# A change to a kernel

A Trainium2 kernel in Tile for eight cores. Each change is traced through the code before it is run; then its result is given, and at the end why.

## The inputs

From the reference program:

~~~python
D_MODEL = 2048
BATCH = 1
SEQ = 256
DEPTH = 1
GDN_HEADS = 8
GDN_DK = 128
GDN_DV = 128
GDN_CONV = 5
GDN_CHUNK = 64
DIFF_HEADS = 8
DIFF_DH = 64
DIFF_DV = 2 * DIFF_DH
Q_BLOCK = 128
N_GROUPS = 4
EXPERTS_PER_GROUP = 8
N_EXPERTS = N_GROUPS * EXPERTS_PER_GROUP
TOP_K = 2
D_EXPERT = 512
MOE_TOKEN_BLOCK = 1024
EPS = 1e-6
GDN_QK = GDN_HEADS * GDN_DK
GDN_V = GDN_HEADS * GDN_DV
DIFF_QK = DIFF_HEADS * 2 * DIFF_DH
DIFF_V = DIFF_HEADS * DIFF_DV
SPLITS = [GDN_QK, GDN_QK, GDN_V, GDN_V, 2 * GDN_HEADS, 2 * GDN_HEADS,
          DIFF_QK, DIFF_QK, DIFF_V, D_MODEL, D_MODEL]
D_IN = sum(SPLITS)
kernel_name = "hybrid_gdn_diffattn_hiermoe_encoder"
F32 = jnp.float32
_drawn_inputs = setup_float32
def setup_float32(seed: int = 0) -> dict:
    key = jax.random.key(0)
    ks = jax.random.split(key, 24)
    nrm = lambda k, shape, scale: jax.random.normal(k, shape, F32) * scale
    gain = lambda k, shape: 1.0 + 0.01 * jax.random.normal(k, shape, F32)
    dt = jnp.exp(jax.random.uniform(ks[5], (DEPTH, 2, GDN_HEADS), F32, math.log(1e-3), math.log(1e-1)))
    return {
        "x": nrm(ks[0], (BATCH, SEQ, D_MODEL), 1.0),
        "g_mix": gain(ks[1], (DEPTH, D_MODEL)),
        "w_in": nrm(ks[2], (DEPTH, D_MODEL, D_IN), D_MODEL ** -0.5),
        "conv_w": nrm(ks[3], (DEPTH, GDN_CONV, 2 * GDN_QK + GDN_V), GDN_CONV ** -0.5),
        "a_log": jnp.log(jax.random.uniform(ks[4], (DEPTH, 2, GDN_HEADS), F32, 1.0, 16.0)),
        "dt_bias": dt + jnp.log(-jnp.expm1(-dt)),
        "gdn_norm_w": gain(ks[6], (DEPTH, GDN_DV)),
        "diff_lambda": nrm(ks[7], (DEPTH, 4, DIFF_DH), 0.1),
        "diff_norm_w": gain(ks[8], (DEPTH, DIFF_DV)),
        "w_branch_a": nrm(ks[9], (DEPTH, GDN_V, D_MODEL), GDN_V ** -0.5),
        "w_branch_d": nrm(ks[10], (DEPTH, DIFF_V, D_MODEL), DIFF_V ** -0.5),
        "w_out": nrm(ks[11], (DEPTH, D_MODEL, D_MODEL), D_MODEL ** -0.5),
        "g_ffn": gain(ks[12], (DEPTH, D_MODEL)),
        "w_group": nrm(ks[13], (DEPTH, D_MODEL, N_GROUPS), D_MODEL ** -0.5),
        "b_group": nrm(ks[14], (DEPTH, N_GROUPS), 0.01),
        "w_router": nrm(ks[15], (DEPTH, D_MODEL, N_EXPERTS), D_MODEL ** -0.5),
        "b_router": nrm(ks[16], (DEPTH, N_EXPERTS), 0.01),
        "w_exp_gate": nrm(ks[17], (DEPTH, N_EXPERTS, D_MODEL, D_EXPERT), D_MODEL ** -0.5),
        "w_exp_up": nrm(ks[18], (DEPTH, N_EXPERTS, D_MODEL, D_EXPERT), D_MODEL ** -0.5),
        "w_exp_down": nrm(ks[19], (DEPTH, N_EXPERTS, D_EXPERT, D_MODEL), D_EXPERT ** -0.5),
        "g_final": gain(ks[20], (D_MODEL,)),
    }
def setup_float32(seed=0):
    import zlib
    import numpy as np
    out = dict(_drawn_inputs(seed))
    spreads = {}
    factors = {'g_mix': 2.763,
     'gdn_norm_w': 3.866,
     'diff_norm_w': 5.784,
     'g_ffn': 3.082,
     'b_group': 3.436,
     'b_router': 3.916,
     'g_final': 5.763}
    for name, (base, spread) in spreads.items():
        noise = np.random.default_rng([zlib.crc32(name.encode()), seed]).standard_normal(out[name].shape)
        drawn = base * np.exp(spread * noise) if base else spread * noise
        out[name] = __import__('jax').numpy.asarray(drawn.astype(out[name].dtype))
    for name, factor in factors.items():
        out[name] = (out[name] * factor).astype(out[name].dtype)
    return out
def setup_inputs():
    return {k: jnp.asarray(v).astype(jnp.bfloat16) for k, v in setup_float32(0).items()}
~~~

## The kernel

This version passes the check below. Parts that the changes do not touch are left out, as marked.

~~~python
import math
import numpy as np
import concourse.bass as bass
import concourse.tile as tile
from concourse import mybir
F32 = mybir.dt.float32
BF = mybir.dt.bfloat16
FH = mybir.dt.float16
AF = mybir.ActivationFunctionType
OP = mybir.AluOpType
AX = mybir.AxisListType
EPS = 1e-6
T = 64
AXES = ("core_a", "core_b", "hbm")
GROUPS = [list(range(8))]
def input_shard_spec():
    return {
        "a_log": (None, None, AXES),
        "dt_bias": (None, None, AXES),
        "w_branch_a": (None, None, AXES),
        "w_branch_d": (None, None, AXES),
        "w_out": (None, None, AXES),
# ... lines 23 to 47 left out
def kernel(tc, ins, outs):
# ... lines 49 to 52 left out
    NC_ = carr.shape[1]
    core = np.zeros((8, 10), np.float32)
    for c in range(8):
        core[c, c] = 1.0
        core[c, 8] = 2.0 ** (-(c + 1))
# ... lines 58 to 64 left out
    from contextlib import ExitStack
    es = ExitStack()
    P = es.enter_context(tc.sbuf_pool(name="pers", bufs=1))
    BIG = es.enter_context(tc.sbuf_pool(name="big", bufs=1))
    PS = es.enter_context(tc.psum_pool(name="ps", bufs=4))
    def mm(out, lhsT, rhs, start=True, stop=True, **k):
        return nc.tensor.matmul(out, lhsT=lhsT, rhs=rhs, start=start, stop=stop, **k)
    V, S, G = nc.vector, nc.scalar, nc.gpsimd
    n_ = [0]
    def ps(tag, shape, dt=F32):
        n_[0] += 1
        return PS.tile(shape, dt, name=f"ps{n_[0]}", tag=tag)
    def big(name, shape, dt, off):
        return BIG.tile(shape, dt, name=name, offset=off)
    class Arena:
        def __init__(self, lo, hi):
            self.o, self.hi = lo, hi
        def __call__(self, name, shape, dt):
            n = mybir.dt.size(dt)
            for a in shape[1:]:
                n *= a
            n = (n + 31) // 32 * 32
            assert self.o + n <= self.hi, (name, self.o + n - self.hi)
            t = big(name, shape, dt, self.o)
            self.o += n
            return t
    S1, R2, R3, R4, R5, RA = 0, 13312, 62464, 111616, 144384, 151552
    AEND = RA + 16384
    wq = {}
    for n, o in (("k", 0), ("q", 4096), ("v", 8192), ("qd", R2), ("kd", R2 + 4096), ("vd", R2 + 8192), ("z", R2 + 12288)):
        wq[n] = big("w_" + n, [128, 16, 128], BF, o)
    wab = big("w_ab", [128, 16, 32], BF, 12288)
    wq["ga"] = big("w_ga", [128, 16, 256], BF, R2 + 16384)
    wq["gd"] = big("w_gd", [128, 16, 256], BF, R2 + 24576)
    xh = big("xh", [128, 16, 256], FH, R2 + 32768)
    xl = big("xl", [128, 16, 256], FH, R2 + 40960)
    x_sb = big("x_sb", [128, 2, 2048], BF, R3)
    x32 = big("x32", [128, 16, 256], F32, R3 + 8192)
    E = Arena(R3 + 24576, R4)
    W = Arena(R4, R5)
    X5 = Arena(R5, R5 + 3456)
    XW = Arena(R5 + 3456, RA)
    wba = big("wba", [128, 8, 256], BF, RA)
    wbd = big("wbd", [128, 8, 256], BF, RA + 4096)
    wo = big("wo", [128, 16, 256], BF, RA + 8192)
    w_in = ins["w_in"]
    chain = []
    DEPTH = [3]
    def wdma(out, in_):
        d = nc.sync.dma_start(out=out, in_=in_)
        if len(chain) >= DEPTH[0]:
            tc.add_manual_dep(
                d.ins, chain[-DEPTH[0]].ins.name,
                mybir.DependencyInfo(mybir.DependencyClass.Sync, mybir.DependencyReason.DATA),
                reason="throttle")
        chain.append(d)
        return d
    kc = P.tile([128, NC_], BF, name="kc")
    corev = P.tile([128, 10], BF, name="corev")
    gmix = P.tile([128, 16], BF, name="gmix")
    gffn = P.tile([128, 16], BF, name="gffn")
    gffo = P.tile([2, 128], BF, name="gffo")
    cwr = P.tile([5, 3, 128], BF, name="cwr")
    alog = P.tile([128, 2], BF, name="alog")
    dtb = P.tile([128, 2], BF, name="dtb")
    gnw = P.tile([128, 1], BF, name="gnw")
    dnw = P.tile([128, 1], BF, name="dnw")
    dlam = P.tile([128, 4, 64], BF, name="dlam")
    wrt = P.tile([128, 2, 36], BF, name="wrt")
    brt = P.tile([128, 36], BF, name="brt")
    xown = P.tile([128, 2, 256], BF, name="xown")
    gown = P.tile([128, 4, 64], BF, name="gown")
    xr = ins["x"][0].rearrange("(t p) d -> p t d", p=128)
    nc.sync.dma_start(out=x_sb[:, 0], in_=xr[:, 0])
    nc.sync.dma_start(out=x_sb[:, 1], in_=xr[:, 1])
    pid = nc.sync.partition_id()
    nc.scalar.dma_start(out=kc[:, 0:128], in_=cdram[:, 0:128])
    nc.scalar.dma_start(out=gmix[:], in_=ins["g_mix"][0].rearrange("(p k) -> p k", k=16))
    wr_ = w_in[0].rearrange("(p k) c -> p k c", k=16)
    offs = {"q": 0, "k": 1024, "v": 2048, "z": 3072, "qd": 4128, "kd": 5152, "vd": 6176}
    def load_head(n):
        wdma(wq[n][:], w_in[0, :, bass.ds(pid * 128 + offs[n], 128)].rearrange("(p k) c -> p k c", k=16))
    load_head("k")
    nc.sync.dma_start(out=kc[:, 128:], in_=cdram[:, 128:])
    wdma(wab[:], wr_[:, :, 4096:4128])
    Y = nc.sync
    Y.dma_start(out=corev[:], in_=core_d[bass.ds(pid, 1), :].broadcast_to([128, 10]))
    Y.dma_start(out=cwr[:], in_=ins["conv_w"][0].rearrange("k (s c) -> k s c", s=3)[:, :, bass.ds(pid * 128, 128)])
    load_head("q")
    Y.dma_start(out=alog[:], in_=ins["a_log"][0, :, 0].partition_broadcast(128))
    Y.dma_start(out=dtb[:], in_=ins["dt_bias"][0, :, 0].partition_broadcast(128))
    load_head("v")
    load_head("qd")
    Y.dma_start(out=gnw[:], in_=ins["gdn_norm_w"][0].rearrange("(p o) -> p o", o=1))
    Y.dma_start(out=dnw[:], in_=ins["diff_norm_w"][0].rearrange("(p o) -> p o", o=1))
    load_head("kd")
    Y.dma_start(out=dlam[:], in_=ins["diff_lambda"][0].partition_broadcast(128))
    load_head("vd")
    Y.dma_start(out=xown[:], in_=ins["x"][0, :, bass.ds(pid * 256, 256)].rearrange("(t p) d -> p t d", p=128))
    load_head("z")
    Y.dma_start(out=wrt[:, :, 4:36], in_=ins["w_router"][0].rearrange("(b p) c -> p b c", p=128))
    Y.dma_start(out=wrt[:, :, 0:4], in_=ins["w_group"][0].rearrange("(b p) c -> p b c", p=128))
    for n, base in (("ga", 7200), ("gd", 9248)):
        for h in range(2):
            wdma(wq[n][64 * h:64 * h + 64], w_in[0, 1024 * h:1024 * h + 1024, bass.ds(pid * 256 + base, 256)].rearrange("(p k) c -> p k c", k=16))
    Y.dma_start(out=gffo[:], in_=ins["g_ffn"][0, bass.ds(pid * 256, 256)].rearrange("(b p) -> b p", b=2))
    Y.dma_start(out=gffn[:], in_=ins["g_ffn"][0].rearrange("(p k) -> p k", k=16))
    wdma(wbd[:], ins["w_branch_d"][0].rearrange("(h p) c -> p h c", p=128))
    Y.dma_start(out=brt[:, 4:36], in_=ins["b_router"][0].partition_broadcast(128))
    Y.dma_start(out=brt[:, 0:4], in_=ins["b_group"][0].partition_broadcast(128))
    wdma(wba[:], ins["w_branch_a"][0].rearrange("(h p) c -> p h c", p=128))
    Y.dma_start(out=gown[:], in_=ins["g_final"][:].rearrange("(j c) -> j c", j=4)[:, bass.ds(pid * 64, 64)].partition_broadcast(128))
    wdma(wo[:, 0:8], ins["w_out"][0, 0:1024].rearrange("(h p) c -> p h c", p=128))
    wdma(wo[:, 8:16], ins["w_out"][0, 1024:2048].rearrange("(h p) c -> p h c", p=128))
    pg_ = nc.gpsimd.partition_id()
    gmix32 = P.tile([128, 16], F32, name="gmix32")
    gff32 = P.tile([128, 16], F32, name="gff32")
    def K(n):
        a, w = cw_at[n]
        return kc[:, a:a + w]
    ident = K("ident")
    identh = P.tile([128, 128], FH, name="identh")
    ident32 = P.tile([128, 128], F32, name="ident32")
    ones32 = P.tile([128, 128], F32, name="ones32")
    onesh = P.tile([128, 128], FH, name="onesh")
    u32 = [P.tile([128, 128], F32, name=f"u32{d}") for d in range(2)]
    ush = P.tile([128, 128], FH, name="ush")
    mhalf = P.tile([128, 8], F32, name="mhalf")
    iotam = P.tile([128, 128], FH, name="iotam")
    V.memset(ones32[:], 1.0)
    V.memset(onesh[:], 1.0)
    V.memset(mhalf[:], -0.5)
    RB1 = P.tile([128, 4096], FH, name="rb1")
    RB2 = P.tile([128, 4, 1056], FH, name="rb2")
    XA = P.tile([128, 4160], FH, name="xa")
    x1all = XA[:, 0:4096].rearrange("p (t r c) -> p t r c", t=2, r=8)
    rrt = P.tile([128, 8, 74], F32, name="rrt")
    r_ya = RB1[:, 0:2048].rearrange("p (r f) -> p r f", r=8)
    r_yd = RB1[:, 2048:4096].rearrange("p (r f) -> p r f", r=8)
    rb2f = RB2[:].rearrange("p a b -> p (a b)")
    r_m = rb2f[:, 0:4096].rearrange("p (r f) -> p r f", r=8)
    rs_r = [RB1[:, j * 1024:(j + 1) * 1024].rearrange("p (r f) -> p r f", r=8) for j in range(4)]
    fr = [RB2[:, j, 0:(1056 if j == 3 else 1024)].rearrange("p (r f) -> p r f", r=8) for j in range(4)]
    cc = es.enter_context(tc.collective(replica_groups=GROUPS, sems=15,
                                        shared_outs=[RB1[:], RB2[:], XA[:], rrt[:]]))
    csem = [0]
    def ag(dst, src, pat="R p f -> S p R f"):
        sm = cc.sems[csem[0]]
        csem[0] += 1
        inc = cc.remote_dma_broadcast_einops(dst, src, remote_sem=sm, repeat=pat)
        cc.wait_inc(sm, inc, acquire=[dst])
    def a2a(dst, src):
        sm = cc.sems[csem[0]]
        csem[0] += 1
        inc = cc.remote_dma_broadcast_einops(dst, src, remote_sem=sm, rearrange="R p S f -> S p R f")
        cc.wait_inc(sm, inc, acquire=[dst])
    ew = {}
    ew_off = {"g0": R3, "g1": R3 + 16384, "u0": R3 + 32768, "u1": R2, "g2": R2 + 16384, "g3": R2 + 32768,
              "u2": R4, "u3": R4 + 16384}
    def load_e(n):
        e = int(n[1])
        ew[n] = big("e" + n, [128, 16, 512], BF, ew_off[n])
        src = ins["w_exp_gate" if n[0] == "g" else "w_exp_up"][0, e].rearrange("(p k) c -> p k c", k=16)
        for h in range(4):
            wdma(ew[n][:, 4 * h:4 * h + 4], src[:, 4 * h:4 * h + 4])
    from collections import deque
    ET_ = mybir.EngineType
    ms = tc.manual_schedule(engines={ET_.PE, ET_.DVE, ET_.Activation, ET_.Pool})
    ms.__enter__()
    ss = P.tile([128, 2], F32, name="ss")
    rstd = P.tile([128, 2], F32, name="rstd")
    junk = big("junk", [128, 2048], BF, R2 + 40960)
    V.tensor_copy(ident32[:], ident)
    V.tensor_copy(identh[:], ident)
    V.tensor_copy(gmix32[:], gmix[:])
    pts = [ps("a", [128, 4, 256], BF) for _ in range(4)]
    for t in range(2):
        S.activation(junk[:], x_sb[:, t], AF.Square, accum_out=ss[:, t:t + 1])
        for k in range(16):
            nc.tensor.transpose(pts[k // 4][:, k % 4, t * 128:(t + 1) * 128], x_sb[:, t, k::16], ident)
    def evac_x(k4):
        sl = slice(4 * k4, 4 * k4 + 4)
        V.tensor_tensor(out=xh[:, sl], in0=pts[k4][:], in1=gmix[:, sl].unsqueeze(2).broadcast_to([128, 4, 256]), op=OP.mult)
        for kk in range(4):
            k = 4 * k4 + kk
            S.activation(x32[:, k], pts[k4][:, kk], AF.Copy, scale=gmix32[:, k:k + 1])
    evac_x(0)
    V.tensor_scalar(out=ss[:], in0=ss[:], scalar1=1.0 / 2048, scalar2=EPS, op0=OP.mult, op1=OP.add)
    G.tensor_tensor(out=rstd[:], in0=ss[:], in1=mhalf[:, 0:2], op=OP.pow)
    evac_x(1)
    evac_x(2)
    diag = E("diag", [128, 2, 128], F32)
    for t in range(2):
        V.tensor_scalar(out=diag[:, t], in0=ident32[:], scalar1=rstd[:, t:t + 1], scalar2=None, op0=OP.mult)
    evac_x(3)
    class Proj:
        def __init__(self, n, tag="a", c=None):
            self.n, self.tag, self.c, self.p = n, tag, c, None
        def mms(self, k0, k1, src=None, start=False, stop=False):
            if self.p is None:
                self.p = ps(self.tag, [128, 256])
            w = wq[self.n][:] if self.c is None else wq[self.n][:, :, self.c * 128:(self.c + 1) * 128]
            x_ = xh if src is None else src
            for k in range(k0, k1):
                mm(self.p[:], w[:, k], x_[:, k], start=(start and k == 0), stop=(stop and k == 15))
        def hi(self, stop=True):
            self.mms(0, 16, start=True, stop=stop)
            return self.p
    def xl_ops(k0, k1):
        for k in range(k0, k1):
            G.tensor_tensor(out=xl[:, k], in0=x32[:, k], in1=xh[:, k], op=OP.subtract)
    pk = Proj("k", "b")
    pk.mms(0, 12, start=True)
    rrow = P.tile([128, 256], F32, name="rrow")
    prr = ps("b", [128, 256])
    for t in range(2):
        mm(prr[:, t * 128:(t + 1) * 128], ones32[:], diag[:, t])
    V.tensor_copy(rrow[:], prr[:])
    pk.mms(12, 16, stop=True)
    cwt = P.tile([128, 3, 5], F32, name="cwt")
    pc = ps("b", [128, 3, 8], BF)
    for s in range(3):
        nc.tensor.transpose(pc[:, s, 0:5], cwr[:, s], ident[0:5, 0:5])
    V.tensor_copy(cwt[:], pc[:, :, 0:5])
    pads, accs, s2 = {}, {}, {}
    cvi = {"k": 1, "q": 0, "v": 2}
    def conv_pad(n, p_):
        pad = E("pad_" + n, [128, 260], F32)
        G.memset(pad[:, 0:2], 0.0)
        G.memset(pad[:, 258:260], 0.0)
        V.tensor_tensor(out=pad[:, 2:258], in0=p_[:], in1=rrow[:], op=OP.mult)
        pads[n] = pad
    def conv_tap(n, j):
        si = cvi[n]
        pad = pads[n]
        if j == 0:
            accs[n] = E("acc_" + n, [128, 256], F32)
            V.tensor_scalar(out=accs[n][:], in0=pad[:, 0:256], scalar1=cwt[:, si, 0:1], scalar2=None, op0=OP.mult)
        else:
            V.scalar_tensor_tensor(out=accs[n][:], in0=pad[:, j:j + 256], scalar=cwt[:, si, j:j + 1], in1=accs[n][:], op0=OP.mult, op1=OP.add)
    ths = {}
    def conv_tanh(n):
        ths[n] = E("th_" + n, [128, 256], F32)
        S.activation(ths[n][:], accs[n][:], AF.Tanh, scale=0.5)
    def conv_out(n):
        sv = W("s2_" + n, [128, 256], F32)
        V.scalar_tensor_tensor(out=sv[:], in0=ths[n][:], scalar=1.0, in1=accs[n][:], op0=OP.add, op1=OP.mult)
        s2[n] = sv
    nrm = {}
    def norm_a(n, scale):
        norm_s(n)
        norm_p(n, scale)
    sqs = {}
    def norm_s(n):
        sqs[n] = E("sq_" + n, [128, 256], F32)
        S.activation(sqs[n][:], s2[n][:], AF.Square)
    def norm_p(n, scale):
        sq = sqs[n]
        pn = ps("b", [128, 2])
        for t in range(2):
            mm(pn[:, t:t + 1], sq[:, t * 128:(t + 1) * 128], ones32[:, 0:1])
        rn = W("rn_" + n, [128, 2], F32)
        V.tensor_scalar(out=rn[:], in0=pn[:], scalar1=1.0 / scale, scalar2=4 * EPS / scale, op0=OP.mult, op1=OP.add)
        G.tensor_tensor(out=rn[:], in0=rn[:], in1=mhalf[:, 0:2], op=OP.pow)
        nrm[n] = rn
    def norm_b(n):
        rn = nrm[n]
        dgs = E("dgs_" + n, [128, 2, 128], F32)
        pr = ps("b", [128, 256])
        for t in range(2):
            V.tensor_scalar(out=dgs[:, t], in0=ident32[:], scalar1=rn[:, t:t + 1], scalar2=None, op0=OP.mult)
            mm(pr[:, t * 128:(t + 1) * 128], ones32[:], dgs[:, t])
        nrm[n] = pr
    def norm_c(n):
        o_ = W("nT_" + n, [128, 2, 128], FH)
        V.tensor_tensor(out=o_[:].rearrange("p t c -> p (t c)"), in0=nrm[n][:], in1=s2[n][:], op=OP.mult)
        return o_
# ... lines 342 to 353 left out
    V.tensor_tensor(out=abm[:], in0=pab[:].rearrange("p t (s h) -> p t s h", h=8),
                    in1=corev[:, 0:8].unsqueeze(1).unsqueeze(1).broadcast_to([128, 2, 4, 8]), op=OP.mult)
    conv_tap("k", 3)
    ab = W("ab", [128, 2, 4], F32)
    V.tensor_reduce(out=ab[:], in_=abm[:], axis=AX.X, op=OP.add)
# ... lines 359 to 365 left out
        V.scalar_tensor_tensor(out=apre[:, t::2], in0=ab[:, t, 0:2], scalar=rstd[:, t:t + 1], in1=dtf[:], op0=OP.mult, op1=OP.add)
    for t in range(2):
        V.tensor_scalar(out=bpre[:, t::2], in0=ab[:, t, 2:4], scalar1=rstd[:, t:t + 1], scalar2=None, op0=OP.mult)
    nmask = {}
    for nm, src, a1, o1, a2, o2 in (("f", "uf", -1e30, OP.mult, None, None), ("b", "ub", -1e30, OP.mult, None, None),
                                    ("Tf", "uf", -1.0, OP.add, 1e30, OP.mult), ("Tb", "ub", -1.0, OP.add, 1e30, OP.mult)):
        nmask[nm] = P.tile([128, 128], BF, name="nm" + nm)
# ... lines 373 to 377 left out
    for b, hi_ in ((16, "bd32"), (32, "bd64"), (64, None)):
        mneg[b] = P.tile([128, 128], BF, name=f"mneg{b}")
# ... lines 380 to 398 left out
    V.tensor_scalar(out=beta[:], in0=beta[:], scalar1=0.5, scalar2=0.5, op0=OP.mult, op1=OP.add)
    conv_pad("q", pq.p)
    norm_b("k")
    V.scalar_tensor_tensor(out=sp[:], in0=apre[:], scalar=0.0, in1=sp[:], op0=OP.max, op1=OP.add)
    g = W("g", [128, 4], F32)
    for d in range(2):
        V.tensor_scalar(out=g[:, 2 * d:2 * d + 2], in0=sp[:, 2 * d:2 * d + 2], scalar1=ea[:, d:d + 1], scalar2=-1.0, op0=OP.mult, op1=OP.mult)
# ... lines 406 to 426 left out
    ET = [W(f"ET{d}", [128, 2, 128], F32) for d in range(2)]
    EE = [W(f"EE{d}", [128, 2, 128], F32) for d in range(2)]
# ... lines 429 to 434 left out
    L, LT = [], []
# ... lines 436 to 448 left out
    def bc2(a):
        return a.unsqueeze(1).broadcast_to([128, 2, 128])
# ... lines 451 to 454 left out
    def qt():
        cnt[0] += 1
        return big(f"gmt{cnt[0]}", [128, 2, 128], FH, GM0 + 512 * (cnt[0] % 16))
    MA = Arena(S1, S1 + 6144)
# ... lines 459 to 468 left out
    def fill(n=1):
        for _ in range(n):
            if fills:
                fills.popleft()()
    def decay_T():
        for d in range(2):
            for t in range(2):
                i = d * 2 + t
                V.scalar_tensor_tensor(out=ET[d][:, t], in0=pgr[:, i], scalar=gc[:, i:i + 1], in1=nmask["Tf" if d == 0 else "Tb"][:],
                                       op0=OP.subtract, op1=OP.add)
            S.activation(ET[d][:], ET[d][:], AF.Exp)
    def small_cols():
        S.activation(egc[:], gc[:, 0:4], AF.Exp)
        V.tensor_tensor(out=ekl[:], in0=gc[:, 4:8], in1=gc[:, 0:4], op=OP.subtract)
        S.activation(ekl[:], ekl[:], AF.Exp)
        V.tensor_tensor(out=be[:], in0=beta[:], in1=egc[:], op=OP.mult)
        V.tensor_scalar(out=bh[:], in0=beta[:], scalar1=0.5, scalar2=None, op0=OP.mult)
    def k_tok():
        pkt = ps("a", [128, 2, 128], FH)
        for t in range(2):
            nc.tensor.transpose(pkt[:, t], kT[:, t], identh[:])
        for t in range(2):
            V.tensor_scalar(out=ktl[:, t], in0=pkt[:, t], scalar1=ekl[:, 3 * t:3 * t + 1], scalar2=None, op0=OP.mult)
    def v_tok():
        pvt = ps("a", [128, 2, 128])
        for t in range(2):
            nc.tensor.transpose(pvt[:, t], s2["v"][:, t * 128:(t + 1) * 128], ident32[:])
        for t in range(2):
            for d in range(2):
                i = d * 2 + t
                S.activation(bv[:, i], pvt[:, t], AF.Copy, scale=bh[:, i:i + 1])
    def q_at():
        pqk = ps("a", [128, 2, 128])
        for t in range(2):
            mm(pqk[:, t], kT[:, t], nT["q"][:, t])
        for d in range(2):
            V.tensor_tensor(out=at[d][:], in0=pqk[:], in1=ET[d][:], op=OP.mult)
# ... lines 506 to 508 left out
    def qk_evac(n, p):
        t_ = W("s_" + n, [128, 256], F32)
        V.scalar_tensor_tensor(out=t_[:], in0=p.p[:], scalar=64.0 ** -0.5 if n == "qd" else 1.0, in1=rrow[:], op0=OP.mult, op1=OP.mult)
        qk[n] = t_
    def vd_mms(t, h):
        if pvd[0] is None:
            pvd[0] = ps("a", [128, 2, 128])
        for k in range(8 * h, 8 * h + 8):
            mm(pvd[0][:, t], xh[:, k, t * 128:(t + 1) * 128], wq["vd"][:, k], start=(k == 0), stop=(k == 15))
    def vd_evac():
        for t in range(2):
            S.activation(vd[:, t], pvd[0][:, t], AF.Copy, scale=rstd[:, t:t + 1])
    def conv_fill(n, j0, j1):
        for j in range(j0, j1):
            conv_tap(n, j)
    def set_q():
        nT["q"] = norm_c("q")
# ... lines 526 to 539 left out
    nlam = P.tile([128, 1], F32, name="nlam")
    dg = W("dg", [128, 1], F32)
    bias = [XW(f"bias{i}", [128, 256], BF) for i in range(2)]
    def lam_part():
        lp = W("lp", [128, 2, 64], F32)
        V.tensor_tensor(out=lp[:], in0=dlam[:, 0::2], in1=dlam[:, 1::2], op=OP.mult)
        lsum = W("lsum", [128, 2], F32)
        V.tensor_reduce(out=lsum[:], in_=lp[:], axis=AX.X, op=OP.add)
        S.activation(lsum[:], lsum[:], AF.Exp)
        V.scalar_tensor_tensor(out=nlam[:], in0=lsum[:, 1:2], scalar=-lam_init, in1=lsum[:, 0:1], op0=OP.add, op1=OP.subtract)
        V.tensor_scalar(out=dg[:], in0=dnw[:], scalar1=(1.0 - lam_init) * 0.5, scalar2=None, op0=OP.mult)
        slope = corev[:, 8:9]
        o0 = cw_at["dist"][0]
        for i in range(2):
            G.tensor_scalar(out=bias[i][:], in0=kc[:, o0 + 128 - 128 * i:o0 + 384 - 128 * i], scalar1=slope, scalar2=None, op0=OP.mult)
# ... lines 555 to 558 left out
    def df_s(i, m):
        p_ = ps("b", [128, 256])
        mm(p_[:], qk["qd"][64 * m:64 * m + 64, i * 128:(i + 1) * 128], qk["kd"][64 * m:64 * m + 64, :], start=True, stop=False)
        mm(p_[:], ident, bias[i][:], start=False, stop=True)
        mx = W(f"mx{i}{m}", [128, 1], F32)
        V.tensor_reduce(out=mx[:], in_=p_[:], axis=AX.X, op=OP.max, negate=True)
        if (i,) not in dfs:
            if not DEs:
                DEs.append(Arena(DE0, DE0 + 4096))
            dfs[i,] = DEs[0](f"sc{i}", [128, 2, 256], FH)
        S.activation(dfs[i,][:, m], p_[:], AF.Exp, bias=mx[:], accum_out=sums[:, i, m:m + 1])
    def df_p(i):
        V.reciprocal(sums[:, i], sums[:, i])
        V.tensor_tensor(out=sums[:, i, 1:2], in0=sums[:, i, 1:2], in1=nlam[:], op=OP.mult)
    def df_t(i):
        pt = ps("b", [128, 2, 2, 128], FH)
        for m in range(2):
            for kt in range(2):
                nc.tensor.transpose(pt[:, m, kt], dfs[i,][:, m, kt * 128:(kt + 1) * 128], identh[:])
        pdT = DEs[0](f"pdT{i}", [128, 2, 2, 128], FH)
        S.copy(pdT[:], pt[:])
        dfs[i] = pdT
    ond = W("ond", [128, 2, 128], F32)
    def df_o(i):
        po_ = ps("b", [128, 2, 128])
        for m in range(2):
            for kt in range(2):
                mm(po_[:, m], dfs[i][:, m, kt], vd[:, kt], start=(kt == 0), stop=(kt == 1))
        t_ = W(f"od0{i}", [128, 128], F32)
        S.activation(t_[:], po_[:, 0], AF.Copy, scale=sums[:, i, 0:1])
        V.scalar_tensor_tensor(out=ond[:, i], in0=po_[:, 1], scalar=sums[:, i, 1:2], in1=t_[:], op0=OP.mult, op1=OP.add)
# ... lines 590 to 593 left out
    def df_n():
        for t in range(2):
            S.activation(junk2[:], ond[:, t], AF.Square, accum_out=dss[:, t:t + 1])
        V.tensor_scalar(out=dss[:], in0=dss[:], scalar1=1.0 / 128, scalar2=EPS, op0=OP.mult, op1=OP.add)
        G.tensor_tensor(out=dss[:], in0=dss[:], in1=mhalf[:, 0:2], op=OP.pow)
    def df_y():
        for t in range(2):
            V.tensor_scalar(out=ond[:, t], in0=ond[:, t], scalar1=dss[:, t:t + 1], scalar2=None, op0=OP.mult)
        pt = ps("b", [128, 2, 128])
        for t in range(2):
            nc.tensor.transpose(pt[:, t], ond[:, t], ident32[:])
        V.tensor_scalar(out=ydT[:], in0=pt[:].rearrange("p t c -> p (t c)"), scalar1=dg[:], scalar2=None, op0=OP.mult)
    zz = W("zz", [128, 256], F32)
    zt = XW("zt", [128, 256], F32)
    def z_a():
        V.tensor_tensor(out=zz[:], in0=pz_.p[:], in1=rrow[:], op=OP.mult)
        S.activation(zt[:], zz[:], AF.Tanh, scale=0.5)
    def z_b():
        V.scalar_tensor_tensor(out=zz[:], in0=zt[:], scalar=1.0, in1=zz[:], op0=OP.add, op1=OP.mult)
        V.tensor_scalar(out=zz[:], in0=zz[:], scalar1=gnw[:], scalar2=0.25, op0=OP.mult, op1=OP.mult)
    tg = {}
    pgt = {}
    def gate(n, b, k0, k1):
        if k0 == 0:
            pgt[n, b] = Proj(n, "a", b)
        pgt[n, b].mms(k0, k1, start=True, stop=True)
        if k1 == 16:
            t_ = S1L(f"tg_{n}{b}", [128, 256], F32)
            V.tensor_tensor(out=t_[:], in0=pgt[n, b].p[:], in1=rrow[:], op=OP.mult)
            S.activation(t_[:], t_[:], AF.Tanh, scale=0.5)
            tg[f"{n}{b}"] = t_
# ... lines 625 to 635 left out
        for nm, src in (("", L[d]), ("T", LT[d])):
# ... lines 637 to 641 left out
        V.tensor_tensor(out=z["XT"][:], in0=bc2(identh[:]), in1=z["DT"][:], op=OP.subtract)
    def masks(b):
        for d in range(2):
            z = st[d]
            for nm, src in (("", L[d]), ("T", LT[d])):
                if b == 64 and nm == "T":
                    continue
                z[f"M{b}" + nm] = MA(f"M{b}{nm}{d}", [128, 2, 128], FH)
                (V if b == 16 else G).tensor_tensor(out=z[f"M{b}" + nm][:], in0=src[:], in1=bc2(mneg[b][:]), op=OP.mult)
    def mm2(lhsT, rhs, addI=None):
        p_ = ps("b", [128, 2, 128])
        for t in range(2):
            mm(p_[:, t], lhsT[:, t], rhs[:, t], start=True, stop=addI is None)
            if addI is not None:
                mm(p_[:, t], identh[:], addI[:, t], start=False, stop=True)
        return p_
    def ev(eng, p_):
        o_ = qt()
        if eng is V:
            V.tensor_copy(o_[:], p_[:])
        else:
            S.copy(o_[:], p_[:])
        return o_
    def addev(p_, q_):
        o_ = qt()
        V.tensor_tensor(out=o_[:], in0=p_[:], in1=q_[:], op=OP.add)
        return o_
# ... lines 669 to 736 left out
        V.scalar_tensor_tensor(out=r_[:], in0=p_[:], scalar=be[:, i2:i2 + 1], in1=bv[:, i2], op0=OP.mult, op1=OP.subtract)
# ... lines 738 to 757 left out
    V.tensor_tensor(out=osum[:], in0=po[:], in1=oq[:], op=OP.add)
# ... lines 759 to 762 left out
    V.tensor_scalar(out=oss[:], in0=oss[:], scalar1=1.0 / 128, scalar2=EPS, op0=OP.mult, op1=OP.add)
# ... lines 764 to 766 left out
        V.tensor_scalar(out=osum[:, t], in0=osum[:, t], scalar1=oss[:, t:t + 1], scalar2=None, op0=OP.mult)
# ... lines 768 to 770 left out
    V.tensor_tensor(out=yaT[:], in0=pt[:].rearrange("p t c -> p (t c)"), in1=zz[:], op=OP.mult)
    ag(r_ya, yaT[:])
    fill(100)
    df_y()
    ag(r_yd, ydT[:])
    gfo = P.tile([128, 2], F32, name="gfo")
    pc = ps("b", [128, 2], BF)
    nc.tensor.transpose(pc[:], gffo[:], ident[0:2, 0:2])
    V.tensor_copy(gfo[:], pc[:])
    wrg = P.tile([128, 2, 36], F32, name="wrg")
    for b in range(2):
        V.tensor_scalar(out=wrg[:, b], in0=wrt[:, b], scalar1=gfo[:, b:b + 1], scalar2=None, op0=OP.mult)
    xownT = P.tile([128, 2, 256], BF, name="xownT")
# ... lines 784 to 787 left out
    V.tensor_copy(xownT[:], pxo[:])
    V.tensor_copy(gff32[:], gffn[:])
    V.tensor_scalar(out=ush[:], in0=K("ub"), scalar1=-1.0, scalar2=1.0, op0=OP.mult, op1=OP.add)
    V.tensor_scalar(out=iotam[:], in0=K("iota"), scalar1=-1000.0, scalar2=None, op0=OP.add)
    for n in ("g0", "g1", "u0", "u1"):
        load_e(n)
    DEPTH[0] = 2
    for n in ("u2", "u3"):
        load_e(n)
    for n, b in (("gd", 0), ("gd", 1)):
        gate(n, b, 0, 16)
    for n in ("g2", "g3"):
        load_e(n)
    M2 = Arena(S1, S1 + 6144)
    mT = M2("mT", [128, 2, 256], FH)
    xsend = S1L("xsend", [128, 2, 256], FH)
    x1T = S1L("x1T", [128, 2, 256], F32)
    rsend = X5("rsend", [128, 2, 37], F32)
    sqx = X5("sqx", [128, 2, 256], F32)
    t1s = []
    for b in range(2):
        pA = ps("a", [128, 256])
        for h in range(8):
            mm(pA[:], wba[:, h, b * 128:(b + 1) * 128], r_ya[:, h], start=(h == 0), stop=(h == 7))
        t1 = M2(f"mt1{b}", [128, 256], F32)
        V.scalar_tensor_tensor(out=t1[:], in0=tg[f"ga{b}"][:], scalar=1.0, in1=pA[:], op0=OP.add, op1=OP.mult)
        t1s.append(t1)
    for b in range(2):
        pD = ps("a", [128, 256])
        for h in range(8):
            mm(pD[:], wbd[:, h, b * 128:(b + 1) * 128], r_yd[:, h], start=(h == 0), stop=(h == 7))
        t2 = M2(f"mt2{b}", [128, 256], F32)
        V.scalar_tensor_tensor(out=t2[:], in0=tg[f"gd{b}"][:], scalar=1.0, in1=pD[:], op0=OP.add, op1=OP.mult)
        V.tensor_tensor(out=mT[:, b], in0=t1s[b][:], in1=t2[:], op=OP.add)
    ag(r_m, mT[:].rearrange("p b t -> p (b t)"))
    plg = ps("b", [128, 2, 37])
    for b in range(2):
        px = ps("a", [128, 256])
        for k in range(16):
            mm(px[:], wo[:, k, b * 128:(b + 1) * 128], r_m[:, k // 2, (k % 2) * 256:(k % 2) * 256 + 256], start=(k == 0), stop=(k == 15))
        V.tensor_tensor(out=x1T[:, b], in0=px[:], in1=xownT[:, b], op=OP.add)
        S.activation(sqx[:, b], x1T[:, b], AF.Square)
    for t in range(2):
        for b in range(2):
            mm(plg[:, t, 0:36], x1T[:, b, t * 128:(t + 1) * 128], wrg[:, b], start=(b == 0), stop=(b == 1))
        for b in range(2):
            mm(plg[:, t, 36:37], sqx[:, b, t * 128:(t + 1) * 128], ones32[:, 0:1], start=(b == 0), stop=(b == 1))
    V.tensor_copy(rsend[:], plg[:])
    ag(rrt[:], rsend[:].rearrange("p t c -> p (t c)"))
    pxt = ps("b", [128, 2, 256])
    for t in range(2):
        for b in range(2):
            nc.tensor.transpose(pxt[:, t, b * 128:(b + 1) * 128], x1T[:, b, t * 128:(t + 1) * 128], ident32[:])
    S.copy(xsend[:], pxt[:])
    ag(x1all, xsend[:], "R p t c -> S p t R c")
    ms.__exit__(None, None, None)
    S1b = Arena(S1, R2)
    xsel = S1b("xsel", [128, 16, 4 * T], FH)
    X5b = Arena(R5, RA)
    Q2 = S1b
    x1o = P.tile([128, 4, 2, 64], FH, name="x1o")
    lg = Q2("lg", [128, 2, 37], F32)
    V.tensor_reduce(out=lg[:], in_=rrt[:].rearrange("p r (t c) -> p t c r", t=2), axis=AX.X, op=OP.add)
    r2 = P.tile([128, 2], F32, name="r2")
    V.tensor_scalar(out=r2[:], in0=lg[:, :, 36], scalar1=1.0 / 2048, scalar2=EPS, op0=OP.mult, op1=OP.add)
    G.tensor_tensor(out=r2[:], in0=r2[:], in1=mhalf[:, 0:2], op=OP.pow)
    ll = Q2("ll", [128, 2, 36], F32)
    for t in range(2):
        V.scalar_tensor_tensor(out=ll[:, t], in0=lg[:, t, 0:36], scalar=r2[:, t:t + 1], in1=brt[:], op0=OP.mult, op1=OP.add)
    gl = ll[:, :, 0:4]
    gm_ = Q2("gmx", [128, 2], F32)
    V.tensor_reduce(out=gm_[:], in_=gl, axis=AX.X, op=OP.max)
    oh = Q2("oh", [128, 2, 4], F32)
    gd_ = Q2("gd_", [128, 2, 4], F32)
    gmb = gm_[:].unsqueeze(2).broadcast_to([128, 2, 4])
    V.tensor_tensor(out=oh[:], in0=gl, in1=gmb, op=OP.is_equal)
    V.tensor_tensor(out=gd_[:], in0=gl, in1=gmb, op=OP.subtract)
    S.activation(gd_[:], gd_[:], AF.Exp)
    gws = Q2("gws", [128, 2], F32)
    V.tensor_reduce(out=gws[:], in_=gd_[:], axis=AX.X, op=OP.add)
    em = Q2("em", [128, 2, 4, 8], F32)
    V.tensor_tensor(out=em[:], in0=ll[:, :, 4:36].rearrange("p t (g e) -> p t g e", e=8),
                    in1=oh[:].unsqueeze(3).broadcast_to([128, 2, 4, 8]), op=OP.mult)
    es_ = Q2("es_", [128, 2, 8], F32)
    V.tensor_reduce(out=es_[:], in_=em[:].rearrange("p t g e -> p t e g"), axis=AX.X, op=OP.add)
    mx8 = Q2("mx8", [128, 2, 8], F32)
    for t in range(2):
        V.max(out=mx8[:, t], in_=es_[:, t])
    v1, v2 = mx8[:, :, 0], mx8[:, :, 1]
    dv = Q2("dv", [128, 2], F32)
    V.tensor_tensor(out=dv[:], in0=v2, in1=v1, op=OP.subtract)
    e2 = Q2("e2", [128, 2], F32)
    S.activation(e2[:], dv[:], AF.Exp)
    w1 = Q2("w1", [128, 2], F32)
    V.scalar_tensor_tensor(out=w1[:], in0=e2[:], scalar=1.0, in1=gws[:], op0=OP.add, op1=OP.mult)
    V.reciprocal(w1[:], w1[:])
    w2 = Q2("w2", [128, 2], F32)
    V.tensor_tensor(out=w2[:], in0=e2[:], in1=w1[:], op=OP.mult)
    V.scalar_tensor_tensor(out=w2[:], in0=dv[:], scalar=0.0, in1=w2[:], op0=OP.is_lt, op1=OP.mult)
    c8 = Q2("c8", [128, 2, 8], F32)
    c8b = Q2("c8b", [128, 2, 8], F32)
    for t in range(2):
        V.tensor_scalar(out=c8[:, t], in0=es_[:, t], scalar1=mx8[:, t, 0:1], scalar2=w1[:, t:t + 1], op0=OP.is_equal, op1=OP.mult)
        V.tensor_scalar(out=c8b[:, t], in0=es_[:, t], scalar1=mx8[:, t, 1:2], scalar2=w2[:, t:t + 1], op0=OP.is_equal, op1=OP.mult)
    V.tensor_tensor(out=c8[:], in0=c8[:], in1=c8b[:], op=OP.add)
    ohs4 = Q2("ohs4", [128, 2, 2, 4], F32)
    V.tensor_tensor(out=ohs4[:], in0=oh[:].unsqueeze(2).broadcast_to([128, 2, 2, 4]),
                    in1=corev[:, 0:8].rearrange("p (g h) -> p h g", h=2).unsqueeze(1).broadcast_to([128, 2, 2, 4]), op=OP.mult)
    ohs = Q2("ohs", [128, 2, 2], F32)
    V.tensor_reduce(out=ohs[:], in_=ohs4[:], axis=AX.X, op=OP.add)
    c84 = Q2("c84", [128, 2, 2, 4], F32)
    V.tensor_tensor(out=c84[:], in0=c8[:].rearrange("p t (h e) -> p t h e", h=2), in1=ohs[:].unsqueeze(3).broadcast_to([128, 2, 2, 4]), op=OP.mult)
    own4 = Q2("own4", [128, 2, 4], F32)
    V.tensor_tensor(out=own4[:], in0=c84[:, :, 0], in1=c84[:, :, 1], op=OP.add)
    flag = Q2("flag", [128, 2, 4], FH)
    V.tensor_scalar(out=flag[:], in0=own4[:], scalar1=0.0, scalar2=None, op0=OP.is_gt)
    ppos = ps("b", [128, 2, 4])
    mm(ppos[:, 0], ush[:], flag[:, 0])
    mm(ppos[:, 1], ush[:], flag[:, 1], start=True, stop=False)
    mm(ppos[:, 1], onesh[:], flag[:, 0], start=False, stop=True)
    posm = Q2("posm", [128, 2, 4], F32)
    V.scalar_tensor_tensor(out=posm[:], in0=flag[:], scalar=-1000.0, in1=ppos[:], op0=OP.mult, op1=OP.add)
    ch = Q2("ch", [128, 2, 4], F32)
    V.tensor_scalar(out=ch[:], in0=own4[:], scalar1=0.5, scalar2=None, op0=OP.mult)
    selG = Q2("selG", [128, 2, 4, T], FH)
    selC = Q2("selC", [128, 2, 4, T], FH)
    for t in range(2):
        for e in range(4):
            V.tensor_scalar(out=selG[:, t, e], in0=iotam[:, 0:T], scalar1=posm[:, t, e:e + 1], scalar2=r2[:, t:t + 1], op0=OP.is_equal, op1=OP.mult)
    for t in range(2):
        for e in range(4):
            G.tensor_scalar(out=selC[:, t, e], in0=iotam[:, 0:T], scalar1=posm[:, t, e:e + 1], scalar2=ch[:, t, e:e + 1], op0=OP.is_equal, op1=OP.mult)
    flag32 = Q2("flag32", [128, 2, 4, 8], FH)
    for t in range(2):
        V.tensor_tensor(out=flag32[:, t], in0=oh[:, t].unsqueeze(2).broadcast_to([128, 4, 8]),
                        in1=c8[:, t].unsqueeze(1).broadcast_to([128, 4, 8]), op=OP.mult)
    V.tensor_scalar(out=flag32[:], in0=flag32[:], scalar1=0.0, scalar2=None, op0=OP.is_gt)
    pcnt = ps("b", [128, 32])
    for t in range(2):
        mm(pcnt[:], onesh[:], flag32[:, t].rearrange("p g e -> p (g e)"), start=(t == 0), stop=(t == 1))
    cmax = P.tile([128, 1], F32, name="cmax")
    cint = P.tile([128, 1], mybir.dt.int32, name="cint")
    V.tensor_reduce(out=cmax[:], in_=pcnt[:], axis=AX.X, op=OP.max)
    V.tensor_copy(cint[:], cmax[:])
    for kp in range(8):
        pgx = ps("a" if kp % 2 else "b", [128, 2, 4 * T])
        for a in range(2):
            k = 2 * kp + a
            for t in range(2):
                mm(pgx[:, a], x1all[:, t].rearrange("p r c -> p (r c)")[:, k::16], selG[:, t].rearrange("p e s -> p (e s)"), start=(t == 0), stop=(t == 1))
        if kp % 2:
            V.tensor_tensor(out=xsel[:, 2 * kp:2 * kp + 2], in0=pgx[:], in1=gffn[:, 2 * kp:2 * kp + 2].unsqueeze(2).broadcast_to([128, 2, 4 * T]), op=OP.mult)
        else:
            for a in range(2):
                S.activation(xsel[:, 2 * kp + a], pgx[:, a], AF.Copy, scale=gff32[:, 2 * kp + a:2 * kp + a + 1])
    selT = Q2("selT", [128, 2, 2, 128], FH)
    pst = ps("b", [128, 2, 2, 128], FH)
    for pr in range(2):
        for t in range(2):
            nc.tensor.transpose(pst[:, pr, t], selC[:, t, 2 * pr:2 * pr + 2].rearrange("p e s -> p (e s)"), identh[:])
    V.tensor_copy(selT[:], pst[:])
    for t in range(2):
        nc.gpsimd.dma_start(out=x1o[:, :, t], in_=x1all[:, t].rearrange("p r c -> p (r c)").rearrange("p (j c) -> p j c", j=4)[:, :, bass.ds(pg_ * 64, 64)])
    hT = []
    for pr in range(2):
        pgu = []
        for wn in ("g", "u"):
            pp = ps("a", [128, 512])
            for k in range(16):
                for q in range(2):
                    e = 2 * pr + q
                    mm(pp[q * T:(q + 1) * T], xsel[:, k, e * T:(e + 1) * T], ew[f"{wn}{e}"][:, k], start=(k == 0), stop=(k == 15))
            pgu.append(pp)
        th = X5b(f"eth{pr}", [128, 512], F32) if pr == 0 else th
        hk = X5b(f"ehk{pr}", [128, 512], FH) if pr == 0 else hk
        S.activation(th[:], pgu[0][:], AF.Tanh, scale=0.5)
        V.scalar_tensor_tensor(out=th[:], in0=th[:], scalar=1.0, in1=pgu[0][:], op0=OP.add, op1=OP.mult)
        V.tensor_tensor(out=hk[:], in0=th[:], in1=pgu[1][:], op=OP.mult)
        pht = ps("b", [128, 4, 128], FH)
        for f in range(4):
            nc.tensor.transpose(pht[:, f], hk[:, f * 128:(f + 1) * 128], identh[:])
        h_ = X5b(f"hT{pr}", [128, 4, 128], FH)
        S.copy(h_[:], pht[:])
        hT.append(h_)
    DEPTH[0] = 3
    wd_off = [RA, R3, R3 + 16384, R3 + 32768]
    wd = []
    for j in range(4):
        wdt = big(f"wd{j}", [128, 4, 4, 512], BF, wd_off[j])
        for e in range(4):
            wdma(wdt[:, e], ins["w_exp_down"][0, e, :, j * 512:(j + 1) * 512].rearrange("(f p) c -> p f c", p=128))
        wd.append(wdt)
    LA = Arena(R2, R2 + 16384)
    LB = Arena(R2 + 16384, R2 + 32768)
    rs_s = LA("rs_s", [128, 4, 8, 2, 64], FH)
    ysbs = [LA(f"ysb{i}", [128, 2, 512], FH) for i in range(2)]
    fs = LA("fs", [128, 4, 132], FH)
    junk4 = LA("junk4", [128, 64], F32)
    fss = LA("fss", [128, 2, 4], F32)
    fs1 = LA("fs1", [128, 2], F32)
    ms2 = tc.manual_schedule(engines={ET_.PE, ET_.DVE, ET_.Activation, ET_.Pool})
    ms2.__enter__()
    def down(j):
        ysb = ysbs[j % 2]
        for pr in range(2):
            py = ps("a", [128, 512])
            for f in range(4):
                for q in range(2):
                    mm(py[q * T:(q + 1) * T], hT[pr][:, f, q * T:(q + 1) * T], wd[j][:, 2 * pr + q, f], start=(f == 0), stop=(f == 3))
            (V.tensor_copy if pr else S.copy)(ysb[:, pr], py[:])
    def scatter(j):
        ysb = ysbs[j % 2]
        for t in range(2):
            pz = ps("b", [128, 512])
            for pr in range(2):
                mm(pz[:], selT[:, pr, t], ysb[:, pr], start=(pr == 0), stop=(pr == 1))
            (V.tensor_copy if t else S.copy)(rs_s[:, j, :, t], pz[:].rearrange("p (s c) -> p s c", s=8))
        a2a(rs_r[j], rs_s[:, j].rearrange("p s t c -> p s (t c)"))
    def reduce_(j):
        pf = ps("b", [128, 2, 64])
        pff = pf[:].rearrange("p t c -> p (t c)")
        mm(pff, identh[:], x1o[:, j].rearrange("p t c -> p (t c)"), start=True, stop=False)
        for r in range(8):
            mm(pff, identh[:], rs_r[j][:, r], start=False, stop=(r == 7))
        for t in range(2):
            S.activation(junk4[:], pf[:, t], AF.Square, accum_out=fss[:, t, j:j + 1])
        V.tensor_tensor(out=fs[:, j, 0:128].rearrange("p (t c) -> p t c", t=2), in0=pf[:], in1=gown[:, j].unsqueeze(1).broadcast_to([128, 2, 64]), op=OP.mult)
        if j == 3:
            V.tensor_reduce(out=fs1[:], in_=fss[:], axis=AX.X, op=OP.add)
            V.tensor_scalar(out=fs1[:], in0=fs1[:], scalar1=1.0 / 2048, scalar2=None, op0=OP.mult)
            V.tensor_copy(fs[:, 3, 128:130], fs1[:])
            V.tensor_tensor(out=fs[:, 3, 130:132], in0=fs1[:], in1=fs[:, 3, 128:130], op=OP.subtract)
            ag(fr[3], fs[:, 3])
        else:
            ag(fr[j], fs[:, j, 0:128])
    for j in range(4):
        down(j)
        if j:
            scatter(j - 1)
        if j > 2:
            reduce_(j - 3)
    scatter(3)
    for j in range(1, 4):
        reduce_(j)
    rf4 = LA("rf4", [128, 4], F32)
    rf = LA("rf", [128, 2], F32)
    V.tensor_reduce(out=rf4[:], in_=fr[3][:, :, 128:132].rearrange("p r f -> p f r"), axis=AX.X, op=OP.add)
    V.scalar_tensor_tensor(out=rf[:], in0=rf4[:, 0:2], scalar=EPS, in1=rf4[:, 2:4], op0=OP.add, op1=OP.add)
    G.tensor_tensor(out=rf[:], in0=rf[:], in1=mhalf[:, 0:2], op=OP.pow)
    out_ds = []
    ot = LB("ot", [128, 2, 4, 512], BF)
    for t in range(2):
        for j in range(4):
            dst = ot[:, t, j].rearrange("p (s c) -> p s c", s=8)
            src = fr[j][:, :, t * 64:t * 64 + 64]
            if j == 3:
                S.activation(dst, src, AF.Copy, scale=rf[:, t:t + 1])
            else:
                V.tensor_scalar(out=dst, in0=src, scalar1=rf[:, t:t + 1], scalar2=None, op0=OP.mult)
        out_d = nc.sync.dma_start(out=outs[0][0, t * 128:(t + 1) * 128, :], in_=ot[:, t].rearrange("p j c -> p (j c)"))
        out_ds.append(out_d)
    nmax = nc.values_load(cint[0:1, 0:1], engines=(ET_.PE, ET_.DVE, ET_.Activation, ET_.Pool, ET_.SP), min_val=0, max_val=256)
    ms2.__exit__(None, None, None)
    with tc.If(nmax > T):
        XB = Arena(S1, S1 + 8192)
        YB = Arena(R3, R4)
        xselx = XB("xselx", [128, 16, 128], FH)
        wst = XB("wst", [128, 4, 512], BF)
        thx = YB("thx", [128, 512], F32)
        hkx = YB("hkx", [128, 512], FH)
        hTx = YB("hTx", [128, 4, 128], FH)
        ysbx = YB("ysbx", [128, 512], FH)
        selTx = YB("selTx", [128, 2, 128], FH)
        selGx = YB("selGx", [128, 2, 128], FH)
        selCx = YB("selCx", [128, 2, 128], FH)
        posx = YB("posx", [128, 2, 4], F32)
        yxs = YB("yxs", [128, 8, 4, 2, 64], FH)
        fsx = YB("fsx", [128, 516], FH)
        fssx = YB("fssx", [128, 2, 4], F32)
        fs1x = YB("fs1x", [128, 2], F32)
        rf4x = YB("rf4x", [128, 4], F32)
        rfx = YB("rfx", [128, 2], F32)
        junkx = YB("junkx", [128, 64], F32)
        otx = YB("otx", [128, 2, 4, 512], BF)
        V.memset(yxs[:], 0.0)
        for p in range(2):
            V.tensor_scalar(out=posx[:], in0=posm[:], scalar1=-float(T + 128 * p), scalar2=None, op0=OP.add)
            for e in range(4):
                for t in range(2):
                    V.tensor_scalar(out=selGx[:, t], in0=iotam[:], scalar1=posx[:, t, e:e + 1], scalar2=r2[:, t:t + 1], op0=OP.is_equal, op1=OP.mult)
                    V.tensor_scalar(out=selCx[:, t], in0=iotam[:], scalar1=posx[:, t, e:e + 1], scalar2=ch[:, t, e:e + 1], op0=OP.is_equal, op1=OP.mult)
                for k in range(16):
                    pgx = ps("a", [128, 128])
                    for t in range(2):
                        mm(pgx[:], x1all[:, t].rearrange("p r c -> p (r c)")[:, k::16], selGx[:, t], start=(t == 0), stop=(t == 1))
                    S.activation(xselx[:, k], pgx[:], AF.Copy, scale=gff32[:, k:k + 1])
                pst = ps("b", [128, 2, 128], FH)
                for t in range(2):
                    nc.tensor.transpose(pst[:, t], selCx[:, t], identh[:])
                V.tensor_copy(selTx[:], pst[:])
                pgu = []
                for nm in ("w_exp_gate", "w_exp_up"):
                    pp = ps("a", [128, 512])
                    src = ins[nm][0, e].rearrange("(p k) c -> p k c", k=16)
                    for h in range(4):
                        nc.sync.dma_start(out=wst[:], in_=src[:, 4 * h:4 * h + 4])
                        for kk in range(4):
                            k = 4 * h + kk
                            mm(pp[:], xselx[:, k], wst[:, kk], start=(k == 0), stop=(k == 15))
                    pgu.append(pp)
                S.activation(thx[:], pgu[0][:], AF.Tanh, scale=0.5)
                V.scalar_tensor_tensor(out=thx[:], in0=thx[:], scalar=1.0, in1=pgu[0][:], op0=OP.add, op1=OP.mult)
                V.tensor_tensor(out=hkx[:], in0=thx[:], in1=pgu[1][:], op=OP.mult)
                pht = ps("b", [128, 4, 128], FH)
                for f in range(4):
                    nc.tensor.transpose(pht[:, f], hkx[:, f * 128:(f + 1) * 128], identh[:])
                S.copy(hTx[:], pht[:])
                for j in range(4):
                    nc.sync.dma_start(out=wst[:], in_=ins["w_exp_down"][0, e, :, j * 512:(j + 1) * 512].rearrange("(f p) c -> p f c", p=128))
                    py = ps("a", [128, 512])
                    for f in range(4):
                        mm(py[:], hTx[:, f], wst[:, f], start=(f == 0), stop=(f == 3))
                    S.copy(ysbx[:], py[:])
                    for t in range(2):
                        pz = ps("b", [128, 512])
                        mm(pz[:], selTx[:, t], ysbx[:])
                        V.tensor_tensor(out=yxs[:, :, j, t], in0=pz[:].rearrange("p (s c) -> p s c", s=8), in1=yxs[:, :, j, t], op=OP.add)
        rx = RB2[:].rearrange("p a b -> p (a b)")[:, 0:4096].rearrange("p (r f) -> p r f", r=8)
        frx = XA[:, 0:4128].rearrange("p (r f) -> p r f", r=8)
        a2a(rx, yxs[:].rearrange("p s j t c -> p s (j t c)"))
        for j in range(4):
            pf = ps("b", [128, 2, 64])
            pff = pf[:].rearrange("p t c -> p (t c)")
            mm(pff, identh[:], x1o[:, j].rearrange("p t c -> p (t c)"), start=True, stop=False)
            for r in range(8):
                mm(pff, identh[:], rs_r[j][:, r], start=False, stop=False)
            for r in range(8):
                mm(pff, identh[:], rx[:, r, j * 128:(j + 1) * 128], start=False, stop=(r == 7))
            for t in range(2):
                S.activation(junkx[:], pf[:, t], AF.Square, accum_out=fssx[:, t, j:j + 1])
            V.tensor_tensor(out=fsx[:, j * 128:(j + 1) * 128].rearrange("p (t c) -> p t c", t=2), in0=pf[:],
                            in1=gown[:, j].unsqueeze(1).broadcast_to([128, 2, 64]), op=OP.mult)
        V.tensor_reduce(out=fs1x[:], in_=fssx[:], axis=AX.X, op=OP.add)
        V.tensor_scalar(out=fs1x[:], in0=fs1x[:], scalar1=1.0 / 2048, scalar2=None, op0=OP.mult)
        V.tensor_copy(fsx[:, 512:514], fs1x[:])
        V.tensor_tensor(out=fsx[:, 514:516], in0=fs1x[:], in1=fsx[:, 512:514], op=OP.subtract)
        ag(frx, fsx[:])
        V.tensor_reduce(out=rf4x[:], in_=frx[:, :, 512:516].rearrange("p r f -> p f r"), axis=AX.X, op=OP.add)
        V.scalar_tensor_tensor(out=rfx[:], in0=rf4x[:, 0:2], scalar=EPS, in1=rf4x[:, 2:4], op0=OP.add, op1=OP.add)
        G.tensor_tensor(out=rfx[:], in0=rfx[:], in1=mhalf[:, 0:2], op=OP.pow)
        for t in range(2):
            for j in range(4):
                V.tensor_scalar(out=otx[:, t, j].rearrange("p (s c) -> p s c", s=8), in0=frx[:, :, j * 128 + t * 64:j * 128 + t * 64 + 64],
                                scalar1=rfx[:, t:t + 1], scalar2=None, op0=OP.mult)
            od = nc.sync.dma_start(out=outs[0][0, t * 128:(t + 1) * 128, :], in_=otx[:, t].rearrange("p j c -> p (j c)"))
            for d_ in out_ds:
                tc.add_manual_dep(od.ins, d_.ins.name, mybir.DependencyInfo(mybir.DependencyClass.Sync, mybir.DependencyReason.DATA), reason="second store of the rows")
    es.close()
~~~

## The check

Each version is built for the chip and then run in the instruction-level simulator with its race detector on. The run must end, and the outputs must be finite and agree with the reference within bounds. A version can fail by a data race, a semaphore race, a deadlock, NaN or inf, wrong values, a read of memory that it has not written, or a refusal by the build. The simulator fills memory that was never written with NaN and refuses most reads of bytes that still belong to an earlier tile. Tile gives a tile its slot at its first write; tiles of one tag take their slots in the order in which the code first writes them, while other ready work may be reordered; a deadlock over slots is found when the kernel is built. The race detector takes semaphore waits and drains, with what follows from them, as order. Queue order serves between TensorE's matmuls and transposes, except in the row-tile case below; on another engine it does not order a compute instruction's write after an earlier compute instruction's read, whatever the distance. It also counts as data races, when nothing orders them, two engines on one PSUM bank and 32-partition quadrant, reads included; two matmuls from different row tiles of one tiling mode into one bank and quadrant; and two Pool instructions in which different Q7 cores both read or both write the same 16 partitions, the cores being counted from each operand's start partition. A wait on an engine's compute instruction covers its earlier compute instructions. Most reads of SBUF or PSUM bytes last written under another tensor's name are refused, padding included.

## Change 1, to the kernel above

~~~diff
--- before.py
+++ after.py
@@ -205,7 +205,7 @@
     r_m = rb2f[:, 0:4096].rearrange("p (r f) -> p r f", r=8)
     rs_r = [RB1[:, j * 1024:(j + 1) * 1024].rearrange("p (r f) -> p r f", r=8) for j in range(4)]
     fr = [RB2[:, j, 0:(1056 if j == 3 else 1024)].rearrange("p (r f) -> p r f", r=8) for j in range(4)]
-    cc = es.enter_context(tc.collective(replica_groups=GROUPS, sems=15,
+    cc = es.enter_context(tc.collective(replica_groups=GROUPS, sems=16,
                                         shared_outs=[RB1[:], RB2[:], XA[:], rrt[:]]))
     csem = [0]
     def ag(dst, src, pat="R p f -> S p R f"):
@@ -907,6 +907,7 @@
     mm(ppos[:, 1], onesh[:], flag[:, 0], start=False, stop=True)
     posm = Q2("posm", [128, 2, 4], F32)
     V.scalar_tensor_tensor(out=posm[:], in0=flag[:], scalar=-1000.0, in1=ppos[:], op0=OP.mult, op1=OP.add)
+    V.tensor_scalar(out=posm[:], in0=posm[:], scalar1=56.0, scalar2=None, op0=OP.add)
     ch = Q2("ch", [128, 2, 4], F32)
     V.tensor_scalar(out=ch[:], in0=own4[:], scalar1=0.5, scalar2=None, op0=OP.mult)
     selG = Q2("selG", [128, 2, 4, T], FH)
@@ -1048,7 +1049,7 @@
         out_ds.append(out_d)
     nmax = nc.values_load(cint[0:1, 0:1], engines=(ET_.PE, ET_.DVE, ET_.Activation, ET_.Pool, ET_.SP), min_val=0, max_val=256)
     ms2.__exit__(None, None, None)
-    with tc.If(nmax > T):
+    with tc.If(nmax > 8):
         XB = Arena(S1, S1 + 8192)
         YB = Arena(R3, R4)
         xselx = XB("xselx", [128, 16, 128], FH)
@@ -1070,6 +1071,11 @@
         junkx = YB("junkx", [128, 64], F32)
         otx = YB("otx", [128, 2, 4, 512], BF)
         V.memset(yxs[:], 0.0)
+        hs = YB("hs", [128, 74], F32)
+        V.memset(hs[:], 0.0)
+        V.tensor_copy(hs[:, 0:72].rearrange("p (t j c) -> p t j c", t=2, j=4), ot[:, :, :, 0:9])
+        ag(rrt[:], hs[:])
+        V.tensor_scalar(out=yxs[:, :, 0, 0, 0], in0=rrt[:, :, 0], scalar1=-3e38, scalar2=0.0, op0=OP.is_lt, op1=OP.mult)
         for p in range(2):
             V.tensor_scalar(out=posx[:], in0=posm[:], scalar1=-float(T + 128 * p), scalar2=None, op0=OP.add)
             for e in range(4):
~~~

### Trace

1. The hunks in order:
- `sems=15` becomes `sems=16` in `tc.collective`.
- An in-place DVE add of 56.0 on `posm` [128,2,4], read later by `selG`, `selC` and `posx`.
- The condition becomes `nmax > 8` instead of `nmax > T`.
- A tile `hs` [128,74] F32 in `YB`, a memset, a copy from `ot[:, :, :, 0:9]`, an `ag` into `rrt`, and a DVE write of `yxs[:, :, 0, 0, 0]` from `rrt[:, :, 0]`.

2. Are there enough semaphores? `csem` counts calls in trace order: `r_ya`, `r_yd`, `r_m`, `rrt`, `x1all` take 0 to 4. Four `a2a` in `scatter` and four `ag` in `reduce_` take 5 to 12. In the If, the new `ag` takes 13, `rx` 14 and `frx` 15. That is sixteen, each used once, so no wait can be met by another call's increments.

3. Does the +56 lose or duplicate a token? A flagged token at position c has `posm = c - 1000 + 56`, and `iotam[:, 0:T]` is -1000 to -937. c=0 lands in slot 56, c=7 in 63, c=8 in none. In the If, pass 0 subtracts 64: c=7 gives -1001 and no match, c=8 gives slot 0, c=135 slot 127. Pass 1 subtracts 192: c=136 is slot 0, c=255 slot 119. Every position is taken once. Unflagged tokens have `posm` of at least 56 and `posx` of at least -136, far above -873. The integers are exact in fp16 and fp32. Slots 0 to 55 have zero columns, so `xsel`, `hT` and `ysb` are finite zeros there.

4. Do all cores branch alike? `cmax` comes from `flag32`, built from the gathered `rrt` over all 32 experts, identical on every core. 256 tokens with two picks over 32 experts average 16, so with distinct picks some count exceeds 8 and the branch is taken everywhere. The branch body now decides the output.

5. `hs` operands. `YB` places `otx` at 16320 to 24512 and `hs` at 24512 to 24832 of 49152 bytes. The memset fills all 74 columns, and the copy has [128,2,4,9] on both sides, 72 columns. `ot` lies in `LB` at R2+16384, outside XB and YB, and is fully written. The `ag` takes [128,74] into [128,8,74], the shape of its first use. The last op has [128,8] in and out, and gives (0 or 1) times 0, so it only writes zero over a memset zero.

6. Can a peer overwrite `rrt` while this core still reads it for `lg`? A peer's `hs` needs its `ot`, which reads `fr[j]` slices from every core. This core's `fr` follows its `reduce_`, `scatter`, `selT`, `selC`, `posm` and so `lg`. The chain runs through semaphores, so the write follows the read.

7. Now the branch reuses RB2: `rx` covers bytes that `fr` held. Can a peer's `a2a(rx, ...)` land before this core reads `fr` for `ot`? `hs` reads a piece of all eight `ot[:, t, j]` writes, the ACT ones at j=3 included, and the `fr[3]` statistics feed `rf` before those. The peer waits for `rrt` from all cores, then writes `yxs` from `rrt[:, :, 0]`, and `yxs` is the source of its `a2a`. Hence every `rx` send follows every core's `fr` reads: the new gather closes it.

8. `frx` covers XA, where `x1all` lives. A peer sends `frx` after its `pf` matmuls read all eight `rx` blocks. This core's `rx` block follows its last `yxs` add, hence its last `x1all` matmul. The `x1o` copy is older still, feeding `reduce_`. Ordered.

9. The rest of the branch. XB is 4096 + 4096 = 8192 bytes, exactly over `xsel`; `posm` and `ch` lie above it. `rs_r` stays in RB1, which `rx` avoids. `rx[:, r, j*128:...]` matches `(j t c)`; 8·516 = 4128 matches `frx`. PSUM tag "a" holds two `pgu` tiles plus at most later ones within four slots, with no cycle. fp16 adds into `yxs` see at most two picks per token. The second store has a Sync dependency on both `out_ds`.

10. In-place `posm`: PSUM is read by the preceding op only; the new one is SBUF to SBUF on DVE. The Trainium skill warns that same-engine read-after-write needs a semaphore; these are ordinary tile accesses outside a critical section, which Tile tracks.

11. Weighing: no fault follows from the printed lines. The riskiest new access is the remote rewrite of `rrt`, closed by the dependence of a peer's `hs` on this core's `fr`. The remaining risk is the branch body now deciding the output. The forecast is a pass.

Verdict before the run: it passes the check (chance of passing: 80 in 100).

### Result

The version passed the check.

## Why change 1 passed

A near version failed with a data race:

~~~text
concourse.bass_interp.WorkerRaceCondition: Worker process crashed during simulation: 1 (exit code 1), 2 (exit code 1), 3 (exit code 1), 4 (exit code 1), 5 (exit code 1), 6 (exit code 1), 7 (exit code 1), 8 (exit code 1)
Worker 1 raised bass_rust.RaceCondition: Multi-core race on rb2_190: prior op issued by core 0, current op issued by core 4 (detected on core 0)
WRITE(rb2_190) without proper synchronization with prior op READ(rb2_190) which is core 0 DVE instruction #236, but this WRITE is only synchronized with core 0 DVE instructions through #231.
[cut]
~~~

From that version to this one:

~~~diff
--- before.py
+++ after.py
@@ -206,5 +206,5 @@
     rs_r = [RB1[:, j * 1024:(j + 1) * 1024].rearrange("p (r f) -> p r f", r=8) for j in range(4)]
     fr = [RB2[:, j, 0:(1056 if j == 3 else 1024)].rearrange("p (r f) -> p r f", r=8) for j in range(4)]
-    cc = es.enter_context(tc.collective(replica_groups=GROUPS, sems=15,
+    cc = es.enter_context(tc.collective(replica_groups=GROUPS, sems=16,
                                         shared_outs=[RB1[:], RB2[:], XA[:], rrt[:]]))
     csem = [0]
@@ -1072,4 +1072,9 @@
         otx = YB("otx", [128, 2, 4, 512], BF)
         V.memset(yxs[:], 0.0)
+        hs = YB("hs", [128, 74], F32)
+        V.memset(hs[:], 0.0)
+        V.tensor_copy(hs[:, 0:72].rearrange("p (t j c) -> p t j c", t=2, j=4), ot[:, :, :, 0:9])
+        ag(rrt[:], hs[:])
+        V.tensor_scalar(out=yxs[:, :, 0, 0, 0], in0=rrt[:, :, 0], scalar1=-3e38, scalar2=0.0, op0=OP.is_lt, op1=OP.mult)
         for p in range(2):
             V.tensor_scalar(out=posx[:], in0=posm[:], scalar1=-float(T + 128 * p), scalar2=None, op0=OP.add)
~~~

The place that breaks without the new lines is RB2. It holds `fr`, which every core reads to build `ot`, and in the branch `rx = RB2[:]...` is rewritten by the peers through `a2a(rx, ...)`. A peer's push must therefore follow this core's last read of `fr`.

The near version lacks the `hs` block. Its message reports a WRITE of `rb2_190` issued by core 4 on core 0, against core 0's DVE READ #236, with the WRITE synchronized only through #231. The message does not name the source lines, but the code leaves one pair. The DVE reads `RB2` only through `fr`, in the `rf4` reduction and in the `V.tensor_scalar(out=dst, in0=src, ...)` lines, and the only push into `RB2` that the code issues after those reads is `a2a(rx, ...)`. Core 4's block of `rx` is columns 2048 to 2559 of `rb2f`, which hold parts of `fr[1]` and `fr[2]`, so the read is one of those `V.tensor_scalar` lines.

In the passing version, `V.tensor_copy(hs[:, 0:72]..., ot[:, :, :, 0:9])` reads a piece of all eight `ot[:, t, j]`, so `ag(rrt[:], hs[:])` leaves a core only after its `fr` reads. `cc.wait_inc` itself executes nothing; `acquire=[dst]` makes later accesses of `rrt` wait. The `yxs[:, :, 0, 0, 0]` write reads `rrt[:, :, 0]`, which holds all eight cores' blocks, and `yxs` is the source of the push. So each push follows every core's `fr` reads. The rule comes from the message and from how `acquire=` works.

On a chip. No chip run of this version is shown, and a pass in the simulator leaves that open.

The trace in hindsight. The forecast was right. Step 7 decided it, naming the `fr` reads, all eight `ot` pieces and the `rrt` to `yxs` link. Step 6 closes the reuse of `rrt` itself. Recounted: calls 5 + 8 + 3 = 16; position 7 takes slot 63 and position 8 slot 0 of pass 0; `otx` ends at byte 24512 of YB and `hs` at 24832 after padding; XB is exactly 8192 bytes. Step 9 took the branch's PSUM slots without a full count, which the build and run settle. The pass settles the doubt about the branch body deciding the output, in the simulator.

To carry over. When a collective buffer is reused for a remote push, check that the push is ordered after every receiver's last read of the buffer, on every engine that reads it, for example because its source depends on data that each receiver sent after that read.
